# A change to a kernel

A Trainium2 kernel in raw Bass. Each change is traced through the code before it is run; then its result is given, and at the end why.

## The inputs

From the reference program:

~~~python
D_MODEL = 1024
BATCH = 1
SEQ = 512
DEPTH = 2
N_A_LAYERS = DEPTH // 2
N_B_LAYERS = DEPTH - N_A_LAYERS
HEAD_DIM = 64
EPS = 1e-6
ROPE_THETA = 10000.0
MLSTM_HEADS = 4
MLSTM_DV = (3 * D_MODEL // 4) // MLSTM_HEADS
MLSTM_DQK = MLSTM_DV // 2
MLSTM_QK_W = MLSTM_HEADS * MLSTM_DQK
MLSTM_V_W = MLSTM_HEADS * MLSTM_DV
MLSTM_CHUNK = 64
GATE_SOFTCAP = 15.0
M_INIT = -1e30
SWA_Q_HEADS = (3 * D_MODEL // 4) // HEAD_DIM
SWA_KV_HEADS = 4
SWA_Q_W = SWA_Q_HEADS * HEAD_DIM
SWA_KV_W = SWA_KV_HEADS * HEAD_DIM
SWA_WINDOW = 128
MEM_TOKENS = 256
MEM_HEADS = 4
MEM_HEAD_DIM = (D_MODEL // 4) // MEM_HEADS
MEM_W = MEM_HEADS * MEM_HEAD_DIM
A_IN_W = 2 * MLSTM_QK_W + 2 * MLSTM_V_W + 2 * MLSTM_HEADS + MEM_W
B_IN_W = SWA_Q_W + MEM_W
MIX_W = MLSTM_V_W + MEM_W
D_FF = ((8 * D_MODEL // 3 + 255) // 256) * 256
CHUNK = 64
Q_BLOCK = 128
N_MIXERS = 2
HEAD_DIM_2 = 128
N_MEM = 256
MEM_WIDTH = MEM_HEADS * HEAD_DIM_2
MIX_WIDTH = 2 * D_MODEL
CONV_WIDTH = MIX_WIDTH - MEM_WIDTH
def setup_inputs(seed=0):
    out = dict(first_inputs(seed))
    for name, value in second_inputs(seed + 1).items():
        if name != "x":
            out[name + "_2"] = value
    return out
def setup_inputs(seed=0):
    import zlib
    import numpy as np
    out = dict(_drawn_inputs(seed))
    spreads = {}
    factors = {'sinks_b': 6.921,
     'mem_ln_g_2': 7.032,
     'mem_ln_b_2': 8.0,
     'a_conv_b_2': 8.0,
     'a_ln_g_2': 6.067,
     'a_ln_b_2': 8.0,
     'a_post_b_2': 3.908,
     'b_w_mkv_2': 4.938,
     'b_post_b_2': 5.681}
    for name, (base, spread) in spreads.items():
        noise = np.random.default_rng([zlib.crc32(name.encode()), seed]).standard_normal(out[name].shape)
        drawn = base * np.exp(spread * noise) if base else spread * noise
        out[name] = __import__('jax').numpy.asarray(drawn.astype(out[name].dtype))
    for name, factor in factors.items():
        out[name] = (out[name] * factor).astype(out[name].dtype)
    return out
~~~

## The kernel

This version passes the check below. Parts that the changes do not touch are left out, as marked.

~~~python
import math
from contextlib import contextmanager
import numpy as np
import concourse.bass as bass
from concourse import mybir
F32 = mybir.dt.float32
F32R = mybir.dt.float32r
I32 = mybir.dt.int32
ALU = mybir.AluOpType
ACT = mybir.ActivationFunctionType
AX = mybir.AxisListType
ENG = mybir.EngineType
P = 128
D = 1024
KB = D // P
SEQ = 512
NT = SEQ // P
MEMT = 2
MEM = MEMT * P
EPS = 1e-6
LN_EPS = 1e-5
NEG = -1e30
UNIT = 2048
LH, LQK, LV = 4, 96, 192
A_IN = 2 * LH * LQK + 2 * LH * LV + 2 * LH + 256
A_CHUNK = A_IN // 6
COL_V, COL_O = 2 * LH * LQK, 2 * LH * LQK + LH * LV
COL_GATE = COL_O + LH * LV
COL_MQ = COL_GATE + 2 * LH
SOFTCAP = 15.0
SH, SKV, HD = 12, 4, 64
DFF = 2816
FB = DFF // P
CONVW, TAPS = 1536, 31
CB = CONVW // P
AH = 12
IH, IHD = 8, 64
TOPK = SEQ // 4
MIXB = 2048 // P
ALPHA = 4.0 ** 0.25
GC_MEM, GC_LNG, GC_LNB = (0, 8), 16, 24
GC_TAP = 32
GC_CB = GC_TAP + CB * TAPS
GC_CG, GC_CBETA = GC_CB + CB, GC_CB + 2 * CB
N_COLS = GC_CB + 3 * CB
R_MIXPOST, R_FFNPOST = (0, 2048), (1024, 3072)
R_APG, R_APB, R_BPG, R_BPB = 4096, 5120, 6144, 7168
R_MIXPRE, R_FFNPRE, R_KV = (8192, 9216), (10240, 11264), 12288
R_MLSTM = 13312
R_GATE = R_MLSTM + LH * LV
R_SINK = R_GATE + 2 * LH
N_ROWS = R_SINK + SH
K_ID, K_ONE = 0, 128
K_BLOCK = 256
K_TRI, K_SWA, K_CAUS, K_INV = K_BLOCK, K_BLOCK + 128, K_BLOCK + 384, K_BLOCK + 896
K_END_1 = K_INV + 32
K_ADM, K_DIST, K_SLOPE = K_BLOCK, K_BLOCK + 512, K_BLOCK + 1024
N_CONST = K_SLOPE + AH
def alibi_slopes(n):
    p = 2 ** int(math.floor(math.log2(n)))
    return [2.0 ** (-8.0 * (i + 1) / p) for i in range(p)] + \
           [2.0 ** (-4.0 * (2 * i + 1) / p) for i in range(n - p)]
# ... lines 63 to 80 left out
class Signal:
    every = []
    def __init__(self, nc, name):
        self.sem, self.n, self.trip = nc.alloc_semaphore(name), 0, None
        Signal.every.append(self)
    def value(self, more=0):
        n = self.n + more
        return n if self.trip is None else self.trip + n
    def now(self, more=0):
        return self.sem, self.value(more)
    def mark(self, ins, by=1):
        ins.then_inc(self.sem, by)
        return self.expect(by)
    def expect(self, by):
        self.n += by
        return self.now()
@contextmanager
def loop(nc, trips, engines, per_trip):
    before = {s: s.n for s in Signal.every}
    with nc.Fori(0, trips, engines=engines) as i:
        for s, by in per_trip.items():
            s.trip = i * by
        yield i
    real = {s: s.n - before[s] for s in Signal.every if s.n != before[s]}
    assert real == {s: b for s, b in per_trip.items() if b}, {s.sem.name: b for s, b in real.items()}
    for s, by in per_trip.items():
        s.trip, s.n = None, before[s] + trips * by
def weave(*lists):
    at = [((i + 0.5) / len(steps), n, i) for n, steps in enumerate(lists) for i in range(len(steps))]
    for _, n, i in sorted(at):
        lists[n][i]()
def wait(engine, *tokens):
    for sem, value in tokens:
        if isinstance(value, int) and value <= 0:
            continue
        engine.wait_ge(sem, value)
PER_TWO_UNITS = {"split_hi": 2, "split_lo": 2, "unit_used": 2, "raw_even": 16, "raw_odd": 16,
                 "bank0_read": 1, "bank1_read": 1, "bank2_read": 1, "bank3_read": 1}
PER_CONV = {**PER_TWO_UNITS, "group_full": 2, "dve_done": 32}
PER_GATE3 = {**PER_TWO_UNITS, "group_full": 14, "bank4_read": 3, "bank5_read": 3, "bank6_read": 3,
             "bank7_read": 3, "dve_done": 112, "pool_done": 4}
PER_GATE4 = {**PER_TWO_UNITS, "group_full": 50, "bank4_read": 12, "bank5_read": 12, "bank6_read": 12,
             "bank7_read": 12, "act_done": 18, "dve_done": 70, "pool_done": 16}
def build(nc, x_in, mem_in, mem2_in, pos_in, cols_in, rows_in, const_in, weights_in, out):
    pe, act, dve, pool, sp = nc.tensor, nc.scalar, nc.vector, nc.gpsimd, nc.sync
    Signal.every = []
    sig = lambda name: Signal(nc, name)
    loaded = sig("loaded")
    mem_there = [sig("mem_there"), sig("mem2_there")]
    x_there = sig("x_there")
    parked = sig("parked")
    mem_park = nc.dram_tensor("mem_park", (2, P, 2048), F32, kind="Internal").ap()
    stored = sig("stored")
    pooled = sig("pool_loads")
    in_row_a, in_row_b = sig("in_row_a"), sig("in_row_b")
    raw = [sig("raw_even"), sig("raw_odd")]
    hi, lo = sig("split_hi"), sig("split_lo")
    used = sig("unit_used")
    full = sig("group_full")
    free = [sig(f"bank{b}_read") for b in range(8)]
    A, V, G = sig("act_done"), sig("dve_done"), sig("pool_done")
    n_units = weights_in.shape[0]
    at = [16512]
    def place(name, shape, dtype=F32, offset=None):
        size = 4 * int(np.prod(shape[1:]))
        if offset is None:
            offset, at[0] = at[0], at[0] + (size + 31) // 32 * 32
        return nc.alloc_sbuf_tensor_at(name, shape, dtype, offset=offset)
    const = place("const", [P, N_CONST])
    cols = place("cols", [P, N_COLS])
    row_a = place("row_a", [P, D])
    row_b = place("row_b", [P, D])
# ... lines 153 to 161 left out
    XH = place("XH", [P, KB, SEQ], F32R)
    XL = place("XL", [P, KB, SEQ], F32R)
    RAW = [place(f"RAW{j}", [P, UNIT]) for j in range(2)]
    WH = [place(f"WH{j}", [P, UNIT], F32R) for j in range(2)]
    WL = [place(f"WL{j}", [P, UNIT], F32R) for j in range(2)]
    big = at[0]
    BIG = (229344 - big) // 32 * 32
    assert BIG >= 2 * FB * SEQ * 4, BIG
    S_buf = [place(f"S{j}", [P, SEQ], offset=x_base + 2048 * j) for j in range(4)]
    T_buf = [place(f"T{j}", [P, SEQ], offset=x_base + 8192 + 2048 * j) for j in range(4)]
# ... lines 172 to 176 left out
    HH = place("HH", [P, FB, SEQ], F32R, offset=big)
    HL = place("HL", [P, FB, SEQ], F32R, offset=big + FB * SEQ * 4)
# ... lines 179 to 181 left out
    mem_kv1 = [place("mem_kv1_0", [P, 2, 2, 256], offset=big + 41088),
               place("mem_kv1_1", [P, 2, 2, 256], offset=big + 2 * FB * SEQ * 4)]
    assert BIG >= 2 * FB * SEQ * 4 + 4096
    m2_parts = [place(f"m2_{part}", [P, KB, MEM], F32R, offset=big + 16384 + 8192 * j)
                for j, part in enumerate(("high", "low"))]
    mem_kv2 = [place(f"mem_kv2_{l}", [P, 2048], offset=big + 8192 * l) for l in range(2)]
    qkT = place("qkT", [P, 2 * LH, SEQ], offset=big + 45184)
    mixed = place("mixed", [P, NT, D], offset=big + 61568)
    mqT = place("mqT", [P, 2, SEQ], offset=big + 77952)
    q_tok = place("q_tok", [P, NT, D], offset=big)
    kv_tok = place("kv_tok", [P, NT, 2 * SKV * HD], offset=big + 16384)
    kT = place("kT", [P, 2, SEQ], offset=big + 24576)
    kT_swapped = place("kT_swapped", [P, 2, SEQ], offset=big + 28672)
    qT = place("qT", [P, KB, SEQ], offset=big + 45184)
    Y = place("Y", [P, MIXB, SEQ], offset=big)
    gate = place("gate", [P, MIXB, SEQ], offset=big + 32768)
    YH = place("YH", [P, KB, SEQ], F32R, offset=big + 32768)
    misc = big + 65536
    YL = place("YL", [P, KB, SEQ], F32R, offset=misc)
    squared = [place(f"squared{j}", [P, SEQ], offset=misc + 16384 + 2048 * j) for j in range(4)]
    mean = place("mean", [P, SEQ], offset=misc + 24576)[:, :]
    dev = place("dev", [P, SEQ], offset=misc + 26624)[:, :]
    PAD = TAPS - 1
    CH = CB // 2
    conv_in = [place("conv_in_0", [P, CH, SEQ + PAD], offset=big + 32768),
               place("conv_in_1", [P, CH, SEQ + PAD], offset=misc)]
    kv2 = [place("kv2_0", [P, 2048], offset=misc + 13056), place("kv2_1", [P, 2048], offset=misc + 12288)]
    S_mem = [place(f"Sm{j}", [P, MEM], offset=misc + 21248 + 1024 * j) for j in range(4)]
    T_mem = [place(f"Tm{j}", [P, MEM], offset=misc + 25344 + 1024 * j) for j in range(3)]
    assert 65536 + 28416 <= BIG
    row_at = 16512 + 4 * N_CONST // 32 * 32 + 32 * (4 * N_CONST % 32 > 0) + (4 * N_COLS + 31) // 32 * 32
    q_now = [place(f"q_now{j}", [P, P], offset=row_at + 512 * j) for j in range(4)]
    odd_taps = place("odd_taps", [P, SEQ], offset=row_at + 2048)
    dkT = place("dkT", [P, SEQ], offset=misc)
    d_val = place("d_val", [P, NT, P], offset=misc + 2048)
    sel = place("sel", [P, NT, SEQ], offset=misc + 4096)
    qiT = place("qiT", [P, 4, SEQ], offset=misc + 20480)
    wi = place("wi", [P, NT, IH], offset=misc + 28672)
    top8 = place("top8", [P, 8], offset=misc + 28800)
    ranking = [place(f"ranking{j}", [P, SEQ], offset=big + 32768 + 2048 * j) for j in range(2)]
    assert 65536 + 28832 <= BIG
    kiT = place("kiT", [P, SEQ], offset=row_at)
    wiT = place("wiT", [P, SEQ], offset=row_at + 2048)
    dvT = place("dvT", [P, SEQ], offset=row_at + 4096)
    relu = [place(f"relu{j}", [P, SEQ], offset=row_at + 4096 + 2048 * j) for j in range(2)]
    S_dsa = [place(f"Sd{j}", [P, SEQ], offset=o) for j, o in enumerate(
        (misc + 20480, misc + 22528, misc + 24576, row_at + 6144))]
    q_dsa = [place(f"q_dsa{j}", [P, P], offset=misc + 26624 + 512 * j) for j in range(4)]
    T_dsa = [place(f"Td{j}", [P, SEQ], offset=row_at + 2048 * j) for j in range(3)]
    bank = [nc.alloc_psum_tensor(f"bank{b}", [P, SEQ], F32) for b in range(8)]
    ring = [0, 0]
    def product_bank():
        b = ring[0] % 4
        ring[0] += 1
        wait(pe, free[b].now())
        return b
    spare = [4, 4]
    def spare_bank():
        b = spare[0] + ring[1] % spare[1]
        ring[1] += 1
        wait(pe, free[b].now())
        return b
    ident = const[:, K_ID:K_ID + P]
    ones = const[:, K_ONE:K_ONE + P]
    def col(base, k):
        return cols[:, base + k:base + k + 1]
    G.mark(pool.memset(minus_half, -0.5))
    G.mark(pool.memset(rms_eps, EPS))
    wait(pool, G.mark(pool.memset(ln_eps, LN_EPS)))
    pos = place("pos", [P, NT], I32, offset=big + 36864)
    mem_tok = [place(f"mem_tok{m}", [P, MEMT, D], offset=big + 57344 + 8192 * m) for m in range(2)]
    loaded.mark(sp.dma_start(const[:, 0:K_END_1], const_in[:, 0:K_END_1]), 16)
    loaded.mark(sp.dma_start(cols[:, :], cols_in), 16)
    t_loaded = loaded.mark(sp.dma_start(pos[:, :], pos_in), 16)
    t_mem = [there.mark(sp.dma_start(mem_tok[m][:, :, :], src[0].rearrange("(t p) d -> p t d", p=P)), 16)
             for m, (there, src) in enumerate(zip(mem_there, (mem_in, mem2_in)))]
    t_rows = pooled.mark(pool.dma_start(
        small_rows[:, 0:2 * LH + SH],
        rows_in[R_GATE:N_ROWS].rearrange("(a n) -> a n", a=1).partition_broadcast(P)), 16)
    def quiet():
        return [s.now() for s in (A, V, G, full, used, lo, *free)]
    def load_row(dst, start, n=D):
        wait(pool, *quiet())
        src = rows_in[start:start + n].rearrange("(a n) -> a n", a=1).partition_broadcast(P)
        return (in_row_a if dst is row_a else in_row_b).mark(pool.dma_start(dst[:, 0:n], src), 16)
    for j in range(2):
        sp.dma_start(RAW[j][:, :], weights_in[j]).then_inc(raw[j].sem, 16)
# ... lines 269 to 274 left out
    def low_parts_on(engine):
        rest_by[0] = engine
        wait(engine, lo.now())
    def split_next():
        j = hi.n % 2
        if hi.trip is None and hi.n >= n_units:
            return
        wait(act, raw[j].expect(16), used.now())
        t = hi.mark(act.activation(WH[j][:, :], RAW[j][:, :], ACT.Copy))
        wait(rest_by[0], t)
        lo.mark(rest_by[0].tensor_tensor(WL[j][:, :], RAW[j][:, :], WH[j][:, :].bitcast(F32), ALU.subtract))
    def split_pieces():
        state = {}
        def piece(q):
            if q == 0:
                state["slot"] = hi.n % 2
                wait(act, raw[state["slot"]].expect(16), used.now())
            j, s, last = state["slot"], slice(q * UNIT // 4, (q + 1) * UNIT // 4), q == 3
            t = (hi if last else A).mark(act.activation(WH[j][:, s], RAW[j][:, s], ACT.Copy))
            wait(dve, t)
            (lo if last else V).mark(dve.tensor_tensor(WL[j][:, s], RAW[j][:, s], WH[j][:, s].bitcast(F32),
                                                       ALU.subtract))
        return [lambda q=q: piece(q) for q in range(4)]
    def three_passes(ps, ah, al, bh, bl, first, last):
        pe.matmul(ps, ah, bh, start=first, stop=False)
        pe.matmul(ps, ah, bl, start=False, stop=False)
        return pe.matmul(ps, al, bh, start=False, stop=last)
    def unit_steps(n, epilogue, widths=(P, P), first=0, source=(XH, XL), split=True, spread=False):
        state, results, steps = {}, [], []
        def begin():
            state["slot"] = used.n % 2
            wait(pe, (lo.sem, used.value(1)))
        def block(c, w, at, kb):
            if kb == 0:
                state["bank"] = product_bank()
            j, b = state["slot"], state["bank"]
            s = slice(kb * 256 + at, kb * 256 + at + w)
            mm = three_passes(bank[b][0:w, 0:n], WH[j][:, s], WL[j][:, s], source[0][:, kb, first:first + n],
                              source[1][:, kb, first:first + n], kb == 0, kb == KB - 1)
            if kb == KB - 1:
                results.append((b, (used if c == len(widths) - 1 else full).mark(mm)))
        def end():
            epilogue(results)
            if split and not spread:
                split_next()
        at = 0
        steps.append(begin)
        for c, w in enumerate(widths):
            steps += [lambda c=c, w=w, at=at, kb=kb: block(c, w, at, kb) for kb in range(KB)]
            at += w
        if spread:
            for q, piece in enumerate(split_pieces()):
                steps[4 * q + 2] = lambda piece=piece, step=steps[4 * q + 2]: (step(), piece())
        steps.append(end)
        return steps
    def unit_features(n, epilogue, widths=(P, P), first=0):
        for step in unit_steps(n, epilogue, widths, first):
            step()
    def chunk_steps(n, k_blocks, tiles, tokens, epilogue, per_unit=4, first=0, ready=None):
        banks, results = [], []
        def unit(k0, split=True):
            ks = range(k0, min(k0 + per_unit, k_blocks))
            end = ks[-1] == k_blocks - 1
            j = used.n % 2
# ... lines 339 to 361 left out
    def chunk_tokens(*args, **more):
        for step in chunk_steps(*args, **more):
            step()
# ... lines 365 to 367 left out
    def settle():
        dve.tensor_copy(small[:, 204:205], ident[:, 0:1])
    def inverse_root(v, eps):
        t = V.mark(dve.tensor_scalar(v, v, eps, None, ALU.add))
        wait(pool, t)
        t = G.mark(pool.tensor_tensor(v, v, minus_half[:, 0:v.shape[-1]], ALU.pow))
        wait(dve, t)
    def rms_scale(src, tiles, ready, junk=None):
        wait(act, *ready)
        wait(dve, *ready)
# ... lines 378 to 388 left out
        inverse_root(small[:, 0:tiles], EPS)
    def turn_split(src, tiles, ready, g=None, b=None, first=0, target=(XH, XL)):
        n = tiles * P
        wait(pe, *ready)
# ... lines 393 to 416 left out
    def root_on_pool(v, eps, ready):
        wait(pool, *ready)
        wait(pool, G.mark(pool.tensor_tensor(v, v, eps[:, 0:v.shape[-1]], ALU.add)))
        return G.mark(pool.tensor_tensor(v, v, minus_half[:, 0:v.shape[-1]], ALU.pow))
    def turn_tile(src, t, ready):
        wait(pe, *ready)
        banks = []
        for half in range(2):
            k = spare_bank()
            for q in range(4):
                kb = 4 * half + q
                mm = pe.transpose(bank[k][:, q * P:(q + 1) * P], src[:, t, kb * P:(kb + 1) * P], ident)
            banks.append((k, full.mark(mm)))
        return banks
    def parts_of_tile(t, banks):
        for half, (k, token) in enumerate(banks):
            ps = bank[k][:, :].rearrange("p (q n) -> p q n", q=4)
            high = XH[:, 4 * half:4 * half + 4, t * P:(t + 1) * P]
            low = XL[:, 4 * half:4 * half + 4, t * P:(t + 1) * P]
            wait(act, token)
            h = A.mark(act.activation(high, ps, ACT.Copy))
            wait(dve, h)
            free[k].mark(dve.tensor_tensor(low, ps, high.bitcast(F32), ALU.subtract))
    def norm_steps(mix=None, row=None, pre=None, squares=True):
        for e in (act, dve, pool):
            wait(e, *quiet())
        rooted, turned = {}, {}
        def square(t, ready):
            if pre is None or not squares:
                rooted[t] = ready
                return
            wait(act, *ready)
            root = x_root[:, t:t + 1]
            a = A.mark(act.activation(xn[:, t, :], x_res[:, t, :], ACT.Square, scale=1.0 / 32, accum_out=root))
            rooted[t] = [root_on_pool(root, rms_eps, [a])]
# ... lines 452 to 467 left out
        def scale_and_turn(t):
            if pre is None:
                turned[t] = turn_tile(x_res, t, rooted[t])
                return
            wait(dve, pre, *rooted[t])
            v = V.mark(dve.scalar_tensor_tensor(out=xn[:, t, :], in0=x_res[:, t, :], scalar=x_root[:, t:t + 1],
                                                in1=row_b[:, :], op0=ALU.mult, op1=ALU.mult))
            turned[t] = turn_tile(xn, t, [v])
        def both(step):
            if step < NT:
                scale_and_turn(step)
            if step:
                parts_of_tile(step - 1, turned[step - 1])
        return [lambda step=step: both(step) for step in range(NT + 1)]
    def norm_and_turn(*args, **more):
        for step in norm_steps(*args, **more):
            step()
        wait(pe, *[f.now() for f in free[4:]])
    def copy_out(dst, sums=None):
        def epilogue(results):
            for t, (b, token) in enumerate(results):
                wait(act, token)
                ps = bank[b][:, 0:dst(t).shape[-1]]
                copied = act.activation(dst(t), ps, ACT.Copy)
                if sums is None:
                    free[b].mark(copied)
                else:
                    wait(act, A.mark(copied))
                    free[b].mark(act.activation(ps, ps, ACT.Square, scale=1.0 / 32, accum_out=sums(t)))
        return epilogue
    compute = [ENG.PE, ENG.Activation, ENG.DVE]
    def signals(per):
        return {s: per[s.sem.name] for s in Signal.every if s.sem.name in per}
    def weights_per_trip(units, more):
        per = {hi: units, lo: units, used: units, raw[0]: 8 * units, raw[1]: 8 * units}
        for s, by in more.items():
            per[s] = per.get(s, 0) + by
        return per
    def chunks(count, n, k_blocks, tokens, dst, sums=None):
        per = {full: NT - 1, free[0]: 1, free[1]: 1, free[2]: 1, free[3]: 1, A: NT if sums else 0}
        with loop(nc, count, compute, weights_per_trip(-(-k_blocks // 4), per)) as i:
            chunk_tokens(n, k_blocks, NT, tokens,
                         copy_out(lambda t: dst(t, i * n), sums and (lambda t: sums(t, i))))
    squares_of_mix = lambda t, chunk: mix_squares[:, bass.ds(chunk + 2 * t, 1)]
    bank_tokens = lambda: [f.now() for f in free]
    def staggered(count, stages, delays):
        for step in range(count + delays[-1]):
            yield [(stage, step - d) for stage, d in reversed(list(zip(stages, delays))) if 0 <= step - d < count]
    def pipeline(jobs, stages, delays=(0, 2, 3, 4)):
        spare[:] = [0, 8]
        for step in staggered(len(jobs), stages, delays):
            for stage, i in step:
                stage(i, jobs[i])
        spare[:] = [4, 4]
    stat = lambda kind, i: small[:, 16 + 8 * kind + i % 8:17 + 8 * kind + i % 8]
    def turn_probabilities(i, width, ready):
        wait(pe, ready)
        k = spare_bank()
        for c in range(width // P):
            mm = pe.transpose(bank[k][:, c * P:(c + 1) * P], scratch[0][i % len(scratch[0])][:, c * P:(c + 1) * P], ident)
        token = full.mark(mm)
        wait(act, token)
        return free[k].mark(act.activation(scratch[1][i % len(scratch[1])][:, 0:width], bank[k][:, 0:width], ACT.Copy))
    def softmax(i, k, width, scale, token, mask=None, sink=None):
        S = scratch[0][i % len(scratch[0])][:, 0:width]
# ... lines 533 to 551 left out
    def reciprocal_of_sum(i, ready, sink=False, width=0):
        wait(dve, ready)
        if sink:
            wait(dve, V.mark(dve.tensor_tensor(stat(2, i), stat(2, i), stat(3, i), ALU.add)))
        v = V.mark(dve.reciprocal(stat(4, i), stat(2, i)))
        if width:
            wait(dve, v)
            S = scratch[0][i % len(scratch[0])][:, 0:width]
            v = V.mark(dve.tensor_scalar(S, S, stat(4, i), None, ALU.mult))
        return v
# ... lines 562 to 565 left out
        def scores(i, job):
            t, h = job
            r = slice(64 * (h % 2), 64 * (h % 2) + 64)
            k = spare_bank()
            mm = pe.matmul(bank[k][:, 0:MEM], qb(h // 2)[r, t * P:(t + 1) * P], mem_kv1[layer][r, 0, h // 2, :],
                           start=True, stop=True)
            got[i] = softmax(i, k, MEM, HD ** -0.5, full.mark(mm))
        def divide(i, job):
            got[i] = got[i], reciprocal_of_sum(i, got[i])
        def turn(i, job):
            got[i] = got[i][1], turn_probabilities(i, MEM, got[i][0])
        def values(i, job):
            t, h = job
            recip, token = got[i]
            wait(pe, token)
            k = spare_bank()
            for c in range(MEMT):
                mm = pe.matmul(bank[k][:, 0:64], scratch[1][i % len(scratch[1])][:, c * P:(c + 1) * P],
                               mem_kv1[layer][:, 1, c, h * 64:(h + 1) * 64], start=c == 0, stop=c == MEMT - 1)
            wait(dve, full.mark(mm), recip)
            free[k].mark(dve.tensor_scalar(mixed[:, t, 768 + h * 64:832 + h * 64], bank[k][:, 0:64],
                                           stat(4, i), None, ALU.mult))
# ... lines 588 to 597 left out
        def keys(dst):
            def epilogue(results):
                for c, (b, token) in enumerate(results):
                    wait(act, token)
                    free[b].mark(act.activation(dst(c), bank[b][:, 0:MEM], ACT.Copy))
            return epilogue
        def first_block(layer):
            unit_features(MEM, keys(lambda c: mem_kv1[layer][:, 0, c, :]), first=MEM * layer)
            chunk_tokens(256, KB, MEMT, from_x, copy_out(lambda t: mem_kv1[layer][:, 1, t, :]), per_unit=8,
                         first=MEM * layer)
# ... lines 608 to 619 left out
        products = []
# ... lines 621 to 627 left out
            def park(layer=layer, kv=kv):
                wait(act, *bank_tokens())
                parked.mark(act.dma_start(mem_park[layer], kv[:, :]), 16)
# ... lines 631 to 637 left out
    def fetch_memory(layer):
        wait(pool, parked.now(), *quiet())
        return pooled.mark(pool.dma_start(kv2[layer][:, :], mem_park[layer]), 16)
    def layer_norm_stats(src, t):
        for c in range(2):
            v = V.mark(dve.bn_stats(small[:, 108 + 12 * t + 6 * c:114 + 12 * t + 6 * c], src[:, 512 * c:512 * c + 512]))
        wait(dve, v)
        v = V.mark(dve.bn_aggr(small[:, 100 + 2 * t:102 + 2 * t], small[:, 108 + 12 * t:120 + 12 * t]))
        wait(dve, v)
        inverse_root(small[:, 101 + 2 * t:102 + 2 * t], LN_EPS)
    def mlstm():
# ... lines 649 to 703 left out
        def scores(i, job):
            t, h = job
            w = (t + 1) * P
            E = scratch[1][i % len(scratch[1])][:, 0:w]
# ... lines 708 to 733 left out
        def turn(i, job):
            got[i] = got[i][1], turn_probabilities(i, (job[0] + 1) * P, got[i][0])
        def values(i, job):
            t, h = job
            recip, token = got[i]
            wait(pe, token)
            k = spare_bank()
            for s in range(t + 1):
                mm = pe.matmul(bank[k][:, 0:LV], scratch[1][i % len(scratch[1])][:, s * P:(s + 1) * P],
                               proj[:, s, COL_V + h * LV:COL_V + (h + 1) * LV], start=s == 0, stop=s == t)
            wait(act, full.mark(mm), recip)
            m = free[k].mark(act.activation(mixed[:, t, h * LV:(h + 1) * LV], bank[k][:, 0:LV], ACT.Copy,
                                            scale=stat(4, i)))
# ... lines 747 to 818 left out
        for src, blocks, dst in ((q_tok, KB, qT), (kv_tok, 2, kT)):
# ... lines 820 to 833 left out
        def scores(i, job):
            t, h = job
            g = h // 3
            r = slice(64 * (h % 2), 64 * (h % 2) + 64)
            keys = kT if h % 2 == g % 2 else kT_swapped
            w = P if t == 0 else 2 * P
            k = spare_bank()
            mm = pe.matmul(bank[k][:, 0:w], qT[r, h // 2, t * P:(t + 1) * P],
                           keys[r, g // 2, (t + 1) * P - w:(t + 1) * P], start=True, stop=True)
            got[i] = softmax(i, k, w, HD ** -0.5, full.mark(mm), mask=const[:, K_SWA + 256 - w:K_SWA + 256],
                             sink=small_rows[:, 8 + h:9 + h])
        def divide(i, job):
            got[i] = got[i], reciprocal_of_sum(i, got[i], sink=True)
        def turn(i, job):
            got[i] = got[i][1], turn_probabilities(i, P if job[0] == 0 else 2 * P, got[i][0])
# ... lines 849 to 862 left out
    silu = [row_b[:, 0:512], row_b[:, 512:1024]]
# ... lines 864 to 868 left out
                def hidden(results):
                    (bg, tg), (bu, tu) = results
                    wait(act, tg, V.now())
                    a = free[bg].mark(act.activation(silu[j], bank[bg][:, :], ACT.Silu))
                    wait(dve, a, tu, A.now())
                    v = free[bu].mark(dve.tensor_tensor(silu[j], silu[j], bank[bu][:, :], ALU.mult))
                    wait(act, v)
                    a = A.mark(act.activation(HH[:, i * 2 + j, :], silu[j], ACT.Copy))
                    wait(dve, a)
                    V.mark(dve.tensor_tensor(HL[:, i * 2 + j, :], silu[j],
                                             HH[:, i * 2 + j, :].bitcast(F32), ALU.subtract))
# ... lines 880 to 884 left out
    def out_first(layer, row):
        turn_split(mixed, NT, [V.now(), A.now(), *bank_tokens()])
        pre = load_row(row_b, R_FFNPRE[layer])
        chunks(2, 512, KB, from_x, lambda t, c: mix_b[:, t, bass.ds(c, 512)], squares_of_mix)
        norm_and_turn(mix_b, row, pre)
# ... lines 890 to 905 left out
    norm_and_turn(pre=pre, squares=False)
    chunks(2, 512, KB, from_x, lambda t, c: q_tok[:, t, bass.ds(c, 512)])
    row = load_row(row_a, R_MIXPOST[1])
    sliding()
# ... lines 910 to 912 left out
    def feature_units(units, epilogue_of, more, pairs=True):
        per = weights_per_trip(2, {full: 2, free[0]: 1, free[1]: 1, free[2]: 1, free[3]: 1, **more})
        with loop(nc, units // 2, compute, per) as i:
            for j in range(2):
                unit_features(SEQ, epilogue_of(i * 2 + j))
    def to_feature(dst, first, func=ACT.Copy):
        def of(unit):
            def epilogue(results):
                for c, (b, token) in enumerate(results):
                    wait(act, token)
                    free[b].mark(act.activation(dst[:, unit * 2 + (first + c), :], bank[b][:, :], func))
            return epilogue
        return of
    order = [*range(AH, MIXB), *range(AH)]
    ready = {}
    def gated(p):
        c = order[p]
        v = V.mark(dve.tensor_tensor(Y[:, c, :], Y[:, c, :], gate[:, c, :], ALU.mult))
        wait(act, v)
        h, _, k = from_y(p)
        ready[p] = A.mark(act.activation(h[:, k, :], Y[:, c, :], ACT.Copy))
    def low_part(p):
        h, l, k = from_y(p)
        wait(dve, ready[p])
        ready[p] = V.mark(dve.tensor_tensor(l[:, k, :], Y[:, order[p], :], h[:, k, :].bitcast(F32), ALU.subtract))
    def out_chunk(c):
        def epilogue(results):
            for t, (b, token) in enumerate(results):
                x = x_res[:, t, c * 512:(c + 1) * 512]
                wait(dve, token)
                v = free[b].mark(dve.scalar_tensor_tensor(out=x, in0=x, scalar=ALPHA, in1=bank[b][:, :],
                                                          op0=ALU.mult, op1=ALU.add))
                wait(dve, v)
                V.mark(dve.bn_stats(small[:, 108 + 12 * t + 6 * c:114 + 12 * t + 6 * c], x))
        return chunk_steps(512, MIXB, NT, from_y, epilogue, ready=ready)
    def second_norm(gain_and_bias, store):
# ... lines 949 to 954 left out
        def finish(t):
            x = x_res[:, t, :]
            v = V.mark(dve.tensor_scalar(x, x, small[:, 100 + 2 * t:101 + 2 * t], small[:, 101 + 2 * t:102 + 2 * t],
                                         ALU.subtract, ALU.mult))
            wait(dve, v)
            v = V.mark(dve.tensor_tensor(x, x, row_a[:, :], ALU.mult))
            engine, done = (pool, G) if t % 2 else (dve, V)
            wait(engine, v)
            return done.mark(engine.tensor_tensor(x, x, row_b[:, :], ALU.add))
        if store:
            for t in range(NT):
# ... lines 966 to 974 left out
    def staged_jobs(jobs, q_ring, S_ring, T_ring):
        got, read, steps = {}, {}, []
        def stage_query(i, job):
            wait(pool, read[i - 4] if i >= 4 else full.now())
            got[i] = G.mark(pool.tensor_copy(q_ring[i % 4][:, :], job["query"]))
        def scores(i, job):
            wait(pe, got[i])
            w = job["width"]
            k = spare_bank()
            token = read[i] = full.mark(pe.matmul(bank[k][:, 0:w], q_ring[i % 4][:, :], job["keys"], start=True, stop=True))
            mask = None
            if job["bias"] is not None:
                S = S_ring[i % len(S_ring)][:, 0:w]
                wait(dve, token)
                wait(dve, job["bias"](S))
                mask = S
            scratch[:] = [S_ring, T_ring]
            got[i] = softmax(i, k, w, P ** -0.5, token, mask=mask)
        def divide(i, job):
            scratch[:] = [S_ring, T_ring]
            got[i] = reciprocal_of_sum(i, got[i], width=job["width"])
        def turn(i, job):
            scratch[:] = [S_ring, T_ring]
            got[i] = turn_probabilities(i, job["width"], got[i])
        def values(i, job):
            wait(pe, got[i])
            k = spare_bank()
            n = job["width"] // P
            for c in range(n):
                mm = pe.matmul(bank[k][:, 0:P], job["value"](c), T_ring[i % len(T_ring)][:, c * P:(c + 1) * P],
                               start=c == 0, stop=c == n - 1)
            wait(act, full.mark(mm))
            free[k].mark(act.activation(job["out"], bank[k][:, 0:P], ACT.Copy))
        for step in staggered(len(jobs), [stage_query, scores, divide, turn, values], (0, 2, 4, 5, 6)):
            def emit(step=step):
                for stage, i in step:
                    stage(i, jobs[i])
            steps += [emit] + [lambda: None] * (len(step) < 5) * 1
        return steps
    def memory_jobs(t, layer):
        kv = kv2[layer]
        return [{"query": Y[:, AH + h, bass.ds(t * P, P)], "keys": kv[:, h * MEM:(h + 1) * MEM], "width": MEM,
                 "bias": None, "value": lambda c, h=h: kv[:, 1024 + 512 * c + h * P:1024 + 512 * c + (h + 1) * P],
                 "out": Y[:, AH + h, bass.ds(t * P, P)]} for h in range(4)]
    def gate_units(i, spread=False):
        return [step for j in range(2)
                for step in unit_steps(SEQ, to_feature(gate, 0, ACT.Silu)(i * 2 + j), spread=spread)]
    everyone = [ENG.PE, ENG.Activation, ENG.DVE, ENG.Pool]
    fetch_memory(0)
    t_const = pooled.mark(pool.dma_start(const[:, K_BLOCK:N_CONST], const_in[:, K_END_1:]), 16)
    unit_features(SEQ, to_feature(Y, AH)(0))
    unit_features(SEQ, to_feature(Y, AH + 2)(0))
    wait(dve, *quiet())
    for half in conv_in:
        v = V.mark(dve.memset(half[:, :, 0:PAD], 0.0))
    def convolve(out, src, c, n):
        def pair(k):
            for tap in range(k, min(k + 2, TAPS)):
                w = cols[:, bass.ds(c * TAPS + (GC_TAP + tap), 1)]
                acc = odd_taps[:, 0:n] if tap % 2 else out
                if tap == 0:
                    V.mark(dve.tensor_scalar(acc, src(tap), w, cols[:, bass.ds(c + GC_CB, 1)], ALU.mult, ALU.add))
                elif tap == 1:
                    V.mark(dve.tensor_scalar(acc, src(tap), w, None, ALU.mult))
                else:
                    wait(dve, V.now(-1))
                    V.mark(dve.scalar_tensor_tensor(out=acc, in0=src(tap), scalar=w, in1=acc,
                                                    op0=ALU.mult, op1=ALU.add))
        def both():
            wait(dve, V.now())
            V.mark(dve.tensor_tensor(out, out, odd_taps[:, 0:n], ALU.add))
            wait(dve, V.now())
        return [lambda k=k: pair(k) for k in range(0, TAPS, 2)] + [both]
    low_parts_on(pool)
    for half in range(2):
        with loop(nc, CH // 2, everyone, signals(PER_CONV)) as i:
            made = {}
            def glu(j):
                def epilogue(results):
                    (ba, ta), (bg, tg) = results
                    wait(act, tg)
                    a = free[bg].mark(act.activation(silu[j], bank[bg][:, :], ACT.Sigmoid))
                    wait(dve, a, ta)
                    made[j] = free[ba].mark(dve.tensor_tensor(conv_in[half][:, i * 2 + j, PAD:PAD + SEQ], silu[j],
                                                              bank[ba][:, :], ALU.mult))
                return epilogue
            c = i + 3 * half
            first_unit, second_unit = unit_steps(SEQ, glu(0)), unit_steps(SEQ, glu(1))
            taps = convolve(Y[:, c, :], lambda k: conv_in[0][:, c, k:k + SEQ], c, SEQ)
            for step in first_unit:
                step()
            wait(dve, made[0])
            weave(second_unit, taps)
    wait(pe, t_const, *quiet())
    wait(act, V.now())
    wait(pool, *quiet())
    with loop(nc, NT, everyone, signals(PER_GATE3)) as i:
        whole = convolve(Y[:, i + CH, :], lambda k: conv_in[1][:, i, k:k + SEQ], i + CH, SEQ)
        quarters = []
        for j in range(2):
            quarters += convolve(Y[:, CB - 2 + j, bass.ds(i * P, P)],
                                 lambda k, j=j: conv_in[1][:, CH - 2 + j, bass.ds(i * P + k, P)], CB - 2 + j, P)
        weave(gate_units(i), staged_jobs(memory_jobs(i, 0), q_now, S_mem, T_mem), whole + quarters)
    low_parts_on(dve)
    scratch[:] = [S_buf, T_buf]
    for e in (pe, dve, act):
        wait(e, *quiet())
    gain_and_bias = load_row(row_a, R_APG), load_row(row_b, R_APB)
    for p in range(4):
        gated(p)
    for p in range(4):
        low_part(p)
    k = spare_bank()
    for c in range(CB):
        mm = pe.matmul(bank[k][:, :], ones, Y[:, c, :], start=c == 0, stop=c == CB - 1)
    wait(dve, full.mark(mm))
    v = free[k].mark(dve.tensor_scalar(mean, bank[k][:, :], 1.0 / CONVW, None, ALU.mult))
    wait(dve, v)
    chunk = out_chunk(0)
    chunk[0](split=False)
    k = spare_bank()
    squares = {}
    for c in range(CB):
        v = V.mark(dve.tensor_tensor(Y[:, c, :], Y[:, c, :], mean, ALU.subtract))
        wait(act, v)
        if c >= 4:
            wait(act, squares[c - 4])
        a = A.mark(act.activation(squared[c % 4][:, :], Y[:, c, :], ACT.Square))
        wait(pe, a)
        squares[c] = full.mark(pe.matmul(bank[k][:, :], ones, squared[c % 4][:, :], start=c == 0, stop=c == CB - 1))
    split_next()
    wait(dve, squares[CB - 1])
    v = free[k].mark(dve.tensor_scalar(dev, bank[k][:, :], 1.0 / CONVW, LN_EPS, ALU.mult, ALU.add))
    wait(act, v)
    a = A.mark(act.activation(dev, dev, ACT.Sqrt))
# ... lines 1110 to 1113 left out
    def normalized(p):
        c = order[p]
        wait(act, V.mark(dve.tensor_tensor(Y[:, c, :], Y[:, c, :], dev, ALU.mult)))
        smooth[p] = A.mark(act.activation(Y[:, c, :], Y[:, c, :], ACT.Silu, scale=col(GC_CG, c), bias=col(GC_CBETA, c)))
    def gated_after(p):
        wait(dve, smooth[p])
        gated(p)
    for step in staggered(CB, [normalized, gated_after, low_part], (0, 2, 3)):
        for stage, i in step:
            stage(MIXB - CB + i)
    for step in chunk[1:] + out_chunk(1):
        step()
    second_norm(gain_and_bias, False)
    t_kv = fetch_memory(1)
    def into(targets):
        def epilogue(results):
            for (dst, w), (b, token) in zip(targets, results):
                wait(act, token)
                free[b].mark(act.activation(dst, bank[b][0:w, :], ACT.Copy))
        return epilogue
    unit_features(SEQ, into([(kiT[0:IHD, :], IHD), (wiT[0:IH, :], IH)]), widths=(IHD, IH))
# ... lines 1135 to 1142 left out
    wait(act, full.mark(mm))
    free[k].mark(act.activation(d_val[:, :, :], bank[k][:, :].rearrange("p (t d) -> p t d", t=NT), ACT.Copy))
    k = spare_bank()
    for t in range(NT):
# ... lines 1147 to 1151 left out
    V.mark(dve.tensor_copy(sel[:, 0, 0:P], const[:, K_ADM + 384:K_ADM + 512]))
    for e in (pe, dve, act, pool):
        wait(e, *bank_tokens(), V.now())
    last_sum = [(V.sem, 0)] * 2
    summed = {}
    def index_scores(t):
        w = (t + 1) * P
        s = ranking[t % 2][:, 0:w]
        def index_head(h):
# ... lines 1161 to 1167 left out
            if h == 0:
                v = V.mark(dve.tensor_scalar(s, relu[0][:, 0:w], wi[:, t, h:h + 1], None, ALU.mult))
            else:
                v = V.mark(dve.scalar_tensor_tensor(out=s, in0=relu[h % 2][:, 0:w], scalar=wi[:, t, h:h + 1],
                                                    in1=s, op0=ALU.mult, op1=ALU.add))
            last_sum[h % 2] = v
        def admissible():
            wait(dve, last_sum[1])
            summed[t] = V.mark(dve.tensor_tensor(s, s, const[:, K_ADM + 512 - w:K_ADM + 512], ALU.add))
        return [lambda h=h: index_head(h) for h in range(IH)] + [admissible]
    def select(t):
        w = (t + 1) * P
        s = ranking[t % 2][:, 0:w]
        def take8():
            wait(dve, summed[t])
            v = V.mark(dve.max(top8[:, :], s))
            wait(dve, v)
            summed[t] = V.mark(dve.match_replace(s, top8[:, :], s, -3e38))
        def to_mask():
            wait(dve, summed[t])
            V.mark(dve.tensor_scalar(sel[:, t, 0:w], s, -2e38, NEG, ALU.is_gt, ALU.mult))
        return [take8] * (TOPK // 8) + [to_mask]
    weave(unit_steps(SEQ, to_feature(Y, AH)(0)) + unit_steps(SEQ, to_feature(Y, AH + 2)(0)), index_scores(1))
    for t in range(1, NT):
        both = unit_steps(SEQ, to_feature(Y, 4 * (t - 1))(0)) + \
            unit_steps(SEQ, to_feature(Y, 4 * t - 2)(0), split=t < NT - 1)
        weave(both, select(t), *([index_scores(t + 1)] if t + 1 < NT else []))
    for e in (pe, act, dve, pool):
        wait(e, t_kv, *quiet())
    with loop(nc, AH // 3, everyone, signals(PER_GATE4)) as i:
        jobs = []
        memory = memory_jobs(i, 1)
        for g in range(3):
            h = i * 3 + g
            for t in range(NT):
                w = (t + 1) * P
                def bias(S, h=h, t=t, w=w):
                    return V.mark(dve.scalar_tensor_tensor(
                        out=S, in0=const[:, K_DIST + 512 - w:K_DIST + 512],
                        scalar=const[:, bass.ds(h + K_SLOPE, 1)], in1=sel[:, t, 0:w],
                        op0=ALU.mult, op1=ALU.add))
                jobs.append({"query": Y[:, h, t * P:(t + 1) * P], "keys": dkT[:, 0:w], "width": w, "bias": bias,
# ... lines 1210 to 1212 left out
        weave(gate_units(i, spread=True), staged_jobs(jobs, q_dsa, S_dsa, T_dsa))
# ... lines 1214 to 1216 left out
    for e in (dve, act):
        wait(e, *quiet())
    for step in staggered(MIXB, [gated, low_part], (0, 1)):
        for stage, p in step:
# ... lines 1221 to 1225 left out
def pack_weights(a):
    units = []
    def add(block):
        flat = block.reshape(P, -1)
        unit = np.zeros((P, UNIT), np.float32)
        unit[:, :flat.shape[1]] = flat
        units.append(unit)
    def rows_of(w):
        return w.reshape(-1, P, w.shape[1]).transpose(1, 0, 2)
    def token_chunks(w, n, per_unit=4):
        r = rows_of(w)
        for c in range(0, w.shape[1], n):
            for k in range(0, r.shape[1], per_unit):
                add(r[:, k:k + per_unit, c:c + n])
    def feature_blocks(w, pairs):
        r = rows_of(w)
        for p in pairs:
            both = np.zeros((P, KB, 256), np.float32)
            at = 0
            for c, n in p:
                both[:, :, at:at + n] = r[:, :, c:c + n]
                at += n
            add(both)
    def memory_first(w):
        return np.concatenate([w[AH * P:], w[:AH * P]])
    def run(start, blocks):
        return [((start + 2 * P * i, P), (start + 2 * P * i + P, P)) for i in range(blocks // 2)]
# ... lines 1253 to 1258 left out
    def first(layer):
        if layer == 0:
            token_chunks(a["w_in_a"][0], A_CHUNK)
        else:
            token_chunks(a["w_in_b"][0], 512)
        token_chunks(a["w_out"][layer], 512)
        feature_blocks(a["w_ffn_in"][layer], [((j * P, P), (DFF + j * P, P)) for j in range(FB)])
        token_chunks(a["w_ffn_out"][layer], 512)
# ... lines 1267 to 1287 left out
def kernel(**inputs):
# ... lines 1289 to 1291 left out
    def by_feature(v):
        return v.reshape(-1, P).T
    taps = a["a_conv_w_2"][0].reshape(TAPS, CB, P).transpose(2, 1, 0).reshape(P, CB * TAPS)
    cols = np.concatenate(
        [by_feature(v) for v in (a["g_mem"][0], a["g_mem"][1], a["mem_ln_g_2"], a["mem_ln_b_2"])]
        + [taps] + [by_feature(v) for v in (a["a_conv_b_2"][0], a["a_ln_g_2"][0], a["a_ln_b_2"][0])], axis=1)
# ... lines 1298 to 1309 left out
    args = [nc.dram_tensor(n, v.shape, mybir.dt.from_np(v.dtype), kind="ExternalInput").ap()
            for n, v in arrays.items()]
    out = nc.dram_tensor("out", (1, SEQ, D), F32, kind="ExternalOutput").ap()
# ... lines 1313 to 1316 left out
~~~

## The check

Each version is built for the chip and then run in the instruction-level simulator with its race detector on. The run must end, and the outputs must be finite and agree with the reference within bounds. A version can fail by a data race, a semaphore race, a deadlock, NaN or inf, wrong values, a read of memory that it has not written, or a refusal by the build. The simulator fills memory that was never written with NaN and refuses most reads of bytes that still belong to an earlier tile.

## Change 1, to the kernel above

~~~diff
--- before.py
+++ after.py
@@ -114,11 +114,13 @@
         if isinstance(value, int) and value <= 0:
             continue
         engine.wait_ge(sem, value)
+APART_CONV, APART_GATE = 9, 17
 PER_TWO_UNITS = {"split_hi": 2, "split_lo": 2, "unit_used": 2, "raw_even": 16, "raw_odd": 16,
                  "bank0_read": 1, "bank1_read": 1, "bank2_read": 1, "bank3_read": 1}
-PER_CONV = {**PER_TWO_UNITS, "group_full": 2, "dve_done": 32}
+PER_CONV = {**PER_TWO_UNITS, "group_full": 2, "dve_done": 33 - APART_CONV, "act_done": APART_CONV,
+            "pool_done": APART_CONV - 1}
 PER_GATE3 = {**PER_TWO_UNITS, "group_full": 14, "bank4_read": 3, "bank5_read": 3, "bank6_read": 3,
-             "bank7_read": 3, "dve_done": 112, "pool_done": 4}
+             "bank7_read": 3, "dve_done": 113 - APART_GATE, "act_done": APART_GATE, "pool_done": 3 + APART_GATE}
 PER_GATE4 = {**PER_TWO_UNITS, "group_full": 50, "bank4_read": 12, "bank5_read": 12, "bank6_read": 12,
              "bank7_read": 12, "act_done": 18, "dve_done": 70, "pool_done": 16}
 def build(nc, x_in, mem_in, mem2_in, pos_in, cols_in, rows_in, const_in, weights_in, out):
@@ -208,9 +210,11 @@
     kv2 = [place("kv2_0", [P, 2048], offset=misc + 13056), place("kv2_1", [P, 2048], offset=misc + 12288)]
     S_mem = [place(f"Sm{j}", [P, MEM], offset=misc + 21248 + 1024 * j) for j in range(4)]
     T_mem = [place(f"Tm{j}", [P, MEM], offset=misc + 25344 + 1024 * j) for j in range(3)]
-    assert 65536 + 28416 <= BIG
+    assert 65536 + 28416 + 2048 <= BIG
     row_at = 16512 + 4 * N_CONST // 32 * 32 + 32 * (4 * N_CONST % 32 > 0) + (4 * N_COLS + 31) // 32 * 32
     q_now = [place(f"q_now{j}", [P, P], offset=row_at + 512 * j) for j in range(4)]
+    apart_taps = place("apart_taps", [P, SEQ], offset=misc + 28416)
+    products = [place(f"product{j}", [P, SEQ], offset=misc + 21248 + 2048 * j) for j in range(2)]
     odd_taps = place("odd_taps", [P, SEQ], offset=row_at + 2048)
     dkT = place("dkT", [P, SEQ], offset=misc)
     d_val = place("d_val", [P, NT, P], offset=misc + 2048)
@@ -1027,24 +1031,40 @@
     wait(dve, *quiet())
     for half in conv_in:
         v = V.mark(dve.memset(half[:, :, 0:PAD], 0.0))
-    def convolve(out, src, c, n):
+    def convolve(out, src, c, n, apart=0, products=None):
+        own = TAPS - apart
+        before = V.now(), G.now()
+        added = {}
+        def weight(tap):
+            return cols[:, bass.ds(c * TAPS + (GC_TAP + tap), 1)]
         def pair(k):
-            for tap in range(k, min(k + 2, TAPS)):
-                w = cols[:, bass.ds(c * TAPS + (GC_TAP + tap), 1)]
+            for tap in range(k, min(k + 2, own)):
                 acc = odd_taps[:, 0:n] if tap % 2 else out
                 if tap == 0:
-                    V.mark(dve.tensor_scalar(acc, src(tap), w, cols[:, bass.ds(c + GC_CB, 1)], ALU.mult, ALU.add))
+                    V.mark(dve.tensor_scalar(acc, src(tap), weight(tap), cols[:, bass.ds(c + GC_CB, 1)],
+                                             ALU.mult, ALU.add))
                 elif tap == 1:
-                    V.mark(dve.tensor_scalar(acc, src(tap), w, None, ALU.mult))
+                    V.mark(dve.tensor_scalar(acc, src(tap), weight(tap), None, ALU.mult))
                 else:
                     wait(dve, V.now(-1))
-                    V.mark(dve.scalar_tensor_tensor(out=acc, in0=src(tap), scalar=w, in1=acc,
+                    V.mark(dve.scalar_tensor_tensor(out=acc, in0=src(tap), scalar=weight(tap), in1=acc,
                                                     op0=ALU.mult, op1=ALU.add))
+        def other(m):
+            product = products[m % 2] if m else apart_taps
+            wait(act, before[0] if m == 0 else before[1] if m < 3 else added[m - 2])
+            added[m] = A.mark(act.activation(product[:, 0:n], src(own + m), ACT.Copy, scale=weight(own + m)))
+            if m:
+                wait(pool, added[m - 1], added[m])
+                added[m] = G.mark(pool.tensor_tensor(apart_taps[:, 0:n], apart_taps[:, 0:n], product[:, 0:n], ALU.add))
         def both():
             wait(dve, V.now())
-            V.mark(dve.tensor_tensor(out, out, odd_taps[:, 0:n], ALU.add))
-            wait(dve, V.now())
-        return [lambda k=k: pair(k) for k in range(0, TAPS, 2)] + [both]
+            v = V.mark(dve.tensor_tensor(out, out, odd_taps[:, 0:n], ALU.add))
+            wait(dve, v)
+            if apart:
+                wait(dve, added[apart - 1])
+                wait(dve, V.mark(dve.tensor_tensor(out, out, apart_taps[:, 0:n], ALU.add)))
+        return [lambda k=k: pair(k) for k in range(0, own, 2)] + [both], \
+            [lambda m=m: other(m) for m in range(apart)]
     low_parts_on(pool)
     for half in range(2):
         with loop(nc, CH // 2, everyone, signals(PER_CONV)) as i:
@@ -1060,21 +1080,23 @@
                 return epilogue
             c = i + 3 * half
             first_unit, second_unit = unit_steps(SEQ, glu(0)), unit_steps(SEQ, glu(1))
-            taps = convolve(Y[:, c, :], lambda k: conv_in[0][:, c, k:k + SEQ], c, SEQ)
+            taps = convolve(Y[:, c, :], lambda k: conv_in[0][:, c, k:k + SEQ], c, SEQ, APART_CONV, products)
             for step in first_unit:
                 step()
             wait(dve, made[0])
-            weave(second_unit, taps)
+            wait(act, made[0])
+            weave(second_unit, *taps)
     wait(pe, t_const, *quiet())
     wait(act, V.now())
     wait(pool, *quiet())
     with loop(nc, NT, everyone, signals(PER_GATE3)) as i:
-        whole = convolve(Y[:, i + CH, :], lambda k: conv_in[1][:, i, k:k + SEQ], i + CH, SEQ)
+        whole, others = convolve(Y[:, i + CH, :], lambda k: conv_in[1][:, i, k:k + SEQ], i + CH, SEQ,
+                                 APART_GATE, silu)
         quarters = []
         for j in range(2):
             quarters += convolve(Y[:, CB - 2 + j, bass.ds(i * P, P)],
-                                 lambda k, j=j: conv_in[1][:, CH - 2 + j, bass.ds(i * P + k, P)], CB - 2 + j, P)
-        weave(gate_units(i), staged_jobs(memory_jobs(i, 0), q_now, S_mem, T_mem), whole + quarters)
+                                 lambda k, j=j: conv_in[1][:, CH - 2 + j, bass.ds(i * P + k, P)], CB - 2 + j, P)[0]
+        weave(gate_units(i), staged_jobs(memory_jobs(i, 0), q_now, S_mem, T_mem), quarters + whole, others)
     low_parts_on(dve)
     scratch[:] = [S_buf, T_buf]
     for e in (pe, dve, act):
~~~

### Trace

1. The diff, hunk by hunk.
 - Constants: `APART_CONV` 9 and `APART_GATE` 17. The `dve_done`, `act_done` and `pool_done` entries of `PER_CONV` and `PER_GATE3` change.
 - Placement: the assert grows by 2048. `apart_taps` goes at misc+28416 and two `products` of 2048 bytes at misc+21248, over `S_mem`.
 - `convolve`: the last `apart` taps become an ACT product and a Pool add. `both` adds `apart_taps`, and two step lists are returned.
 - Conv loops: nine taps apart through `products`, plus `wait(act, made[0])`.
 - Gate loop: 17 taps apart through `silu` (the halves of `row_b`), with `quarters + whole` reordered.

2. Counts. In the conv trip own = 22, so DVE marks V 22 + 1 + 1 = 24 = 33 - 9. ACT marks A 9 times; Pool marks G for m = 1..8, 8 times. In the gate trip `whole` falls from 32 to 14 + 2 = 16, so 112 - 16 = 96 = 113 - 17. A is 17, and G is 4 queries + 16 = 20 = 3 + 17. The table and code agree, given the old totals.

3. Space. `apart_taps` ends at misc+30464 = big + 96000. Known bytes: 16512 + 5184 (const) + 1760 (cols) + 8192 (rows) + 32768 (XH, XL) + 49152 (RAW, WH, WL) = 113568. A `[P, NT, D]` float32 `x_res` would add 16384, giving 129952 and BIG up to 99392 before the small tiles. The remaining 3392 bytes must hold the small tiles of the left-out lines, among them `small` (over 820 bytes) and `small_rows`. Their sizes are in left-out lines 153 to 161, so the exact total cannot be formed; nothing printed shows a refusal. Overlaps inside misc: `conv_in_1` ends at 13008, `kv2_0` runs 13056..21248, `products` 21248..25344, `T_mem` 25344..28416. `apart_taps` starts after all of them.

4. Operands. `act.activation(..., ACT.Copy, scale=weight(...))` takes a [P,1] SBUF scale; the Trainium skill's ScalarE page allows per-partition pointer operands. Pool's `tensor_tensor` has only SBUF operands, so the PSUM ban is not touched. The bare `products = []` in the memory code sits in a nested function and does not rebind this name. Legal on the printed lines.

5. Weave order, conv trip. `other(8)` sits at 8.5/9 = 0.944, `both` at 11.5/12 = 0.958, and the second unit's `end` at 17.5/18 = 0.972. So `added[8]` exists when `both` reads it. In the gate trip `other(16)` is at 0.971 and the last `both` at 41.5/42 = 0.988. No missing key, and no wait on an increment emitted behind its waiter.

6. Does ACT read `conv_in[0]` before it is written? In trip 0, c = 0 comes from `glu(0)`, and `wait(act, made[0])` covers it. In trip 1, c = 1 came from the preceding trip's `glu(1)`, an earlier DVE instruction than the new `made[0]`; the Trainium skill's PSUM page calls the VectorE queue strict FIFO. The padding memsets mark V before `before[0]` is taken, and m = 0 waits on that. Closed by these two waits.

7. Reuse of `products` and `apart_taps` in the conv loops. m = 0 waits `before[0]`, so the previous trip's final DVE read of `apart_taps` is over; that read waited `added[8]`, the last Pool add. m = 1 and m = 2 wait `before[1]`, all earlier Pool adds. m = 3 waits `added[1]`, a G token for the last read of `products[1]`; m = 8 waits `added[6]` for slot 0. Pool waits `added[m - 1], added[m]` before each add, which orders the running sum as well. The ring closes.

8. Gate loop, ACT input. `whole` reads `conv_in[1][:, i]`, i = 0..3. Index 3 is written in trip 1 of half 1, before that half's last trip, so the V wait covers it. Indices 4 and 5 are read only by `quarters` on DVE. Closed.

9. Gate loop, first write of `silu`. For m = 1, `product = products[m % 2]` is `silu[1]`. Who used it last? `glu(1)` of the last conv trip: ACT wrote the sigmoid, then DVE read it in `made[j] = free[ba].mark(dve.tensor_tensor(..., silu[j], bank[ba][:, :], ALU.mult))`. That read marks only a bank semaphore, not V. It is emitted in `end` (0.972), after the trip's last V mark in `both` (0.958).

10. Does an ACT wait cover that read? ACT issues, in order: the sigmoid, `split_next` with `wait(act, raw..., used.now())`, `wait(act, V.now())`, then m = 0 on `before[0]` and m = 1 on `before[1]`. `used` is reached at the unit's last PE matmul, before the multiply. V's value is reached at `both`, before the multiply. `before[1]` is `G.now()`, reached by `other(8)`'s Pool add at 0.944, also before the multiply. `wait(pool, *quiet())` does include the bank semaphores, but it precedes no increment that ACT waits for: G's value was already reached. None of these covers the multiply.

11. Can PE carry the order? `wait(pe, t_const, *quiet())` holds PE for the multiply, so a later PE token seen by ACT would do. In the gate trip m = 1 is at 1.5/17 = 0.088. The first gate epilogue is step 17 of 36, at 0.486. Memory `scores` for job 0 is at staged step 2; each of the ten steps has a filler, so it is entry 4 of 20, at 0.225. m = 1 therefore comes before any new PE token reaches ACT. Inside the conv loops the same buffer was protected because `product_bank` made PE wait the bank before the token `tg` that ACT waits for; this path skips that.

12. `silu[0]` at m = 2: its last reader is `glu(0)`'s multiply, issued before the trip's taps, so V's final count lies behind it in the DVE queue. Covered. In later gate trips the previous `silu` readers are Pool adds, and `before[1]` covers them. The exposed access is `silu[1]` in gate trip 0.

13. Does loop entry order it? The printed `loop` calls only `nc.Fori` and counts tokens across trips. The code places explicit waits between the loops, and nothing printed shows a drain there. Whether Fori itself synchronizes is not shown.

14. After the gate loop, `load_row(row_b, ...)` waits `quiet()` on Pool, with A and G included, before overwriting `silu`. `S_mem` over `products` is first written for work after PE's `quiet()`, which includes G. Both close.

15. Weighing. Counts, ring and operands hold; the space total is unproven but unobjectionable. An open access is ACT's m = 1 write to `silu[1]` against the last conv trip's DVE read, with no semaphore path between them. Timing probably separates them, since ACT does a 2048-column split and a product first, but timing is not order. The forecast is a data race on `row_b`'s second half at the start of the gate loop.

Verdict before the run: it fails with a data race (chance of passing: 21 in 100).

### Result

The version failed with a data race.

~~~text
RaceCondition: Single-core race (core 0)
WRITE(row_b_52) without proper synchronization with prior op READ(row_b_52) which is DVE instruction #1175, but this WRITE is only synchronized with DVE instructions through #1174.
Prior Instruction I-9394 : DVE TensorTensor out=[dt.float32@conv_in_1_107_set:R[DVE_tmp_9403][[3252, 128], [1, 512]]] in=[dt.float32@row_b_52_set+512:[[1024, 128], [1, 512]], dt.float32@bank2_set:[[512, 128], [1, 512]]] op=AluOpType.mult  update:S[bank2_read]++1
Current Instruction I-9617 : ACT Activation out=[dt.float32@row_b_52_set+512:[[1024, 128], [1, 512]]] in=[dt.float32@conv_in_1_107_set:R[Activation_tmp_9609][[3252, 128], [1, 512]], 0, dt.float32@cols_50_set:R[Activation_tmp_9615][[440, 128], [1, 1]], 0] func=ActivationFunctionType.Copy  update:S[act_done]++1
~~~

## Trying a fix

Steps 9 and 10 found this: DVE #1175 (I-9394) is the `glu(1)` multiply, reading `row_b_52` at +512 and updating only `bank2_read`; ACT I-9617 writes there, covered through #1174. ACT needs the bank token before the gate loop.

~~~diff
--- before.py
+++ after.py
@@ -1088,5 +1088,5 @@
             weave(second_unit, *taps)
     wait(pe, t_const, *quiet())
-    wait(act, V.now())
+    wait(act, V.now(), *bank_tokens())
     wait(pool, *quiet())
     with loop(nc, NT, everyone, signals(PER_GATE3)) as i:
~~~

`bank_tokens()` includes the final `bank2_read` increment, so ACT passes the gate loop's entry only after the multiply. Every counted increment is already emitted, which adds no cycle, and no trip count or address changes. Later trips reuse `silu` behind `before[1]`; quarter 1 reads block 5 after DVE has waited on quarter 0's marks. A second fault hidden behind this one remains the main risk, but the other buffer rings close. Chance of passing: 88 in 100.

The patched version passed the check.

The run confirms that a bank token on ACT closes the pair and that no second fault followed; the patched version was not run on a chip. The patch cures the fault and keeps the whole change. It orders slightly more than needed: `bank_tokens()` takes eight tokens where one would do, and the m = 0 product can no longer overlap the multiply. A wait on that token just before m = 1 would be narrower.

## Why change 1 failed

A write must be ordered after the earlier read, here by a wait on a token that follows it; the message and the code show this. In the kernel before change 1 `silu` was not reused there, and `load_row(row_b, ...)` waits `quiet()`.

The Trainium skill's overview calls unsynchronised engine accesses a real hazard. A chip lacks the order too, though ACT's 2048-column split and the m = 0 product likely separate the pair; not run.

The trace in hindsight. Steps 9 to 11 decided it. Step 10 overstates: "it precedes no increment that ACT waits for" is false, since at m = 3 ACT waits `added[1]`, a Pool increment behind that wait. The true fact is that no such increment comes before m = 1, so the finding stands.

The positions 0.944, 0.958, 0.972, 0.088, 0.225 and 0.486 recount correctly, as do the counts 24, 96 and 20. The result settles step 13's doubt: the checker credited no order from `Fori` entry. The build got past step 3's space total, which rested on left-out placements.

To carry over. When a scratch buffer gains a new writer after a loop, find the semaphore that its last reader marks, and check that the new writer's engine waits for that increment or for another token that is ordered after the read. A V token taken in front of that read does not cover a read that marks only a bank semaphore.
